# A change to a kernel

A Trainium2 kernel in raw Bass. Each change is traced through the code before it is run; then its result is given, and at the end why.

## The inputs

From the reference program:

~~~python
D_MODEL = 1024
BATCH = 1
SEQ = 2048
DEPTH = 1
CHUNK = 64
Q_BLOCK = 128
D_MIX = D_MODEL
DIFF_HEADS = 4
DIFF_QK_DIM = 64
DIFF_V_DIM = 2 * DIFF_QK_DIM
DIFF_WIDTH = DIFF_HEADS * DIFF_V_DIM
MLA_HEADS = 4
MLA_Q_RANK = 256
MLA_KV_RANK = 128
MLA_NOPE_DIM = 128
MLA_ROPE_DIM = 64
MLA_QK_DIM = MLA_NOPE_DIM + MLA_ROPE_DIM
MLA_V_DIM = 128
MLA_WIDTH = MLA_HEADS * MLA_V_DIM
ROPE_THETA = 10000.0
REL_BUCKETS = 32
REL_MAX_DIST = 128
RMS_EPS = 1e-6
NEG_INF = -1e30
COL_DIFF_Q = DIFF_HEADS * 2 * DIFF_QK_DIM
COL_DIFF_K = DIFF_HEADS * 2 * DIFF_QK_DIM
COL_DIFF_V = DIFF_WIDTH
COL_MLA_CQ = MLA_Q_RANK
COL_MLA_CKV = MLA_KV_RANK
COL_MLA_KR = MLA_ROPE_DIM
COL_GATE = D_MIX
IN_COLS = COL_DIFF_Q + COL_DIFF_K + COL_DIFF_V + COL_MLA_CQ + COL_MLA_CKV + COL_MLA_KR + COL_GATE
D_DN = 512
DN_HEADS = 4
DN_HEAD_DIM = 128
CONV_WIDTH = 4
D_ATT = 512
ATT_HEADS = 8
ATT_HEAD_DIM = 64
DILATED_PATTERNS = ((128, 1), (512, 4), (2048, 16))
N_BUCKETS = 32
MAX_DISTANCE = 2048
def setup_inputs(seed=0):
    out = dict(first_inputs(seed))
    for name, value in second_inputs(seed + 1).items():
        if name != "x":
            out[name + "_2"] = value
    return out
def setup_inputs(seed=0):
    import zlib
    import numpy as np
    out = dict(_drawn_inputs(seed))
    spreads = {}
    factors = {'rel_bias': 4.235,
     'ada_b': 4.332,
     'norm_g': 3.74,
     'diff_q_norm': 8.0,
     'diff_k_norm': 8.0,
     'diff_lambda': 8.0,
     'diff_sub_norm': 3.977,
     'mla_q_a_norm': 8.0,
     'mla_kv_a_norm': 8.0,
     'w_uq': 3.994,
     'w_uk': 4.279,
     'mla_q_norm': 8.0,
     'mla_k_norm': 8.0,
     'q_norm_w_2': 8.0,
     'k_norm_w_2': 8.0,
     'rel_bias_2': 14.494,
     'a_log_2': 3.899,
     'dt_bias_2': 3.282,
     'dn_norm_w_2': 6.566}
    for name, (base, spread) in spreads.items():
        noise = np.random.default_rng([zlib.crc32(name.encode()), seed]).standard_normal(out[name].shape)
        drawn = base * np.exp(spread * noise) if base else spread * noise
        out[name] = __import__('jax').numpy.asarray(drawn.astype(out[name].dtype))
    for name, factor in factors.items():
        out[name] = (out[name] * factor).astype(out[name].dtype)
    return out
~~~

## The kernel

This version passes the check below. Parts that the changes do not touch are left out, as marked.

~~~python
import math
from contextlib import ExitStack
import numpy as np
import concourse.bass as bass
from concourse import mybir
F32 = mybir.dt.float32
I32 = mybir.dt.int32
ALU = mybir.AluOpType
ACT = mybir.ActivationFunctionType
X_AXIS = mybir.AxisListType.X
P = 128
S = 2048
D = 1024
TILES = S // P
KD = D // P
# ... lines 16 to 18 left out
DIFF_HEADS, QK = 4, 64
MLA_HEADS, NOPE, ROPE = 4, 128, 64
MQK = NOPE + ROPE
HALF = ROPE // 2
Q_RANK, KV_RANK = 256, 128
BUCKETS = 32
BIAS_LEN = 3 * P
# ... lines 26 to 31 stand in the diff
    if isinstance(value, int) and value <= 0:
        return
    eng.wait_ge(sem, value)
# ... lines 35 to 42 left out
def is_tile(t, n):
    return isinstance(t, int) and t == n
class Chain:
    def __init__(self, eng, sem):
        self.eng, self.sem, self.base, self.count = eng, sem, 0, 0
# ... lines 48 to 58 left out
    def sb(self, name, shape, dt=F32):
        return self.ctx.enter_context(self.nc.sbuf_tensor(f"{self.name}_{name}", shape, dt))
    def ps(self, name, shape=(P, 512)):
        return self.ctx.enter_context(self.nc.psum_tensor(f"{self.name}_{name}", list(shape), F32))
    def sem(self, name):
        sem = self.ctx.enter_context(self.nc.semaphore(f"{self.name}_{name}", self.FIRST_SEM + len(self.sems)))
        self.sems.append(sem)
        return sem
# ... lines 67 to 222 left out
            link(dve.tensor_tensor(g["shift"][:, :], p_col[:, 0:KD], bcol[:, 0:KD], ALU.add))
            link(dve.tensor_tensor(scol[:, :], p_col[:, KD:2 * KD], bcol[:, KD:2 * KD], ALU.add))
            link(dve.scalar_tensor_tensor(g["gain"][:, :], scol[:, :], 1.0, gcol[:, :], ALU.add, ALU.mult))
            dve.wait_ge(s_gate, 1)
            link(dve.tensor_tensor(g["gate"][:, :], p_gate[:, :], bgate[:, :], ALU.add))
CHUNKS = {"c": (3 * 512, 448), "dq": (0, 512), "dk": (512, 512), "dv": (1024, 512),
# ... lines 229 to 231 left out
RING_NAMES = [n for n, _ in RING_ORDER]
RING = 4
def ring_slot(name, parity):
    return (len(RING_ORDER) * parity + RING_NAMES.index(name)) % RING
# ... lines 236 to 243 left out
def project_one(nc, g, a):
    with ExitStack() as ctx:
        m = Memory(nc, ctx, "p1")
        w_in = m.sb("w_in", [P, KD, IN_1])
        w_uq = m.sb("w_uq", [P, 2, MLA_HEADS * MQK])
        w_ukv = m.sb("w_ukv", [P, 2, 512])
        x_in = m.sb("x_in", [P, 2, D])
        xs = m.sb("xs", [P, 2, D])
        junk, junk_c = m.sb("junk", [P, 2, D]), m.sb("junk_c", [P, 384])
        hT = m.sb("hT", [P, 2, KD, P])
# ... lines 254 to 258 left out
        cT = m.sb("cT", [P, 3, P])
        kr = m.sb("kr", [P, 2, ROPE])
        pj = m.sb("pj", [P, 16, QK])
        sqd = m.sb("sqd", [P, 16, QK])
        pjn = m.sb("pjn", [P, 16, QK])
        qk = m.sb("qk", [P, 8, MQK])
# ... lines 265 to 278 left out
        p_x = [m.ps(f"p_x{i}", [P, 4, P]) for i in range(2)]
        ring = [m.ps(f"ring{i}") for i in range(RING)]
        p_t = [m.ps(f"p_t{i}", [P, 4, P]) for i in range(2)]
        s_w, s_g, s_x = m.sem("w"), m.sem("g"), [m.sem("x0"), m.sem("x1")]
        made = {n: m.sem("made_" + n) for n in RING_NAMES}
        used = {n: m.sem("used_" + n) for n in RING_NAMES}
        s_ssx, s_vx, s_rx, s_xs = (m.sem(x) for x in ("ssx", "vx", "rx", "xs"))
        s_xT, s_hA, s_hV = m.sem("xT"), m.sem("hA"), m.sem("hV")
        s_ssc, s_vc, s_rc = (m.sem(x) for x in ("ssc", "vc", "rc"))
        s_sqd, s_vd, s_rd, s_pjn = (m.sem(x) for x in ("sqd", "vd", "rd", "pjn"))
        s_qa, s_rot, s_sqq, s_vq, s_rq, s_qkn = (m.sem(x) for x in ("qa", "rot", "sqq", "vq", "rq", "qkn"))
        s_tm, s_te = m.sem("tm"), m.sem("te")
        o_d, o_q, o_v, o_vm, o_g = (m.sem(x) for x in ("o_d", "o_q", "o_v", "o_vm", "o_g"))
        s_sp = m.sem("sp")
# ... lines 293 to 381 left out
        def _(act):
            def stats_x(t, u):
                act.wait_ge(s_x[u], (t - u) * 8 + 16)
                wait_from(act, s_vx, t - 1)
                act.activation(junk[:, u, :], x_in[:, u, :], ACT.Square,
                               accum_out=ssx[:, u:u + 1]).then_inc(s_ssx, 1)
            def scale_x(t, u):
# ... lines 389 to 400 stand in the diff
            def body(t, u):
# ... lines 402 to 414 stand in the diff
                    act.wait_ge(made["c"], t + 1)
                    wait_from(act, s_vc, t)
                    c = ring[ring_slot("c", u)]
# ... lines 418 to 421 left out
                    wait_from(act, s_pjn, t)
                    chunk("dq", t, u, pj[:, 0:8, :].rearrange("p h d -> p (h d)"), ACT.Copy)
                    chunk("dk", t, u, pj[:, 8:16, :].rearrange("p h d -> p (h d)"), ACT.Copy)
                if not is_tile(t, 0):
                    wait_from(act, s_qkn, t - 1)
                    for j in range(2):
# ... lines 428 to 430 left out
                        act.activation(pe_raw[:, 2 * j:2 * j + 2, :], src[:, :, NOPE:MQK],
                                       ACT.Copy).then_inc(used[f"q{j}"], 1)
                    act.wait_ge(made["kn"], t)
                    act.activation(qk[:, 4:8, 0:NOPE], ring[ring_slot("kn", u)][:, :].rearrange(
                        "p (h d) -> p h d", h=4), ACT.Copy).then_inc(used["kn"], 1)
                    act.activation(pe_raw[:, 4:8, :], wide(kr[:, 1 - u, :], 1, 4), ACT.Copy).then_inc(s_qa, 1)
                    wait_from(act, o_vm, (t - 1) * 16)
                    act.wait_ge(made["vm"], t)
                    act.activation(st_vm[:, :], ring[ring_slot("vm", u)][:, :], ACT.Copy).then_inc(used["vm"], 1)
# ... lines 440 to 445 stand in the diff
            pairs(act, body)
            body(TILES, 0)
        @block.tensor
        def _(pe):
            def turn_bank(t, j, srcs, ready, value):
                pe.wait_ge(ready, value)
                wait_from(pe, s_te, t * 6 + j - 1)
                for n, src in enumerate(srcs):
                    last = pe.transpose(p_t[j % 2][:, n, :], src, g["ident"][:, :])
                last.then_inc(s_tm, 1)
            def free(name, t):
                other, tile = ring_before(name, t)
                wait_from(pe, used[other], tile + 1)
            def chunk(name, t, u):
                lo, n = CHUNKS[name]
                free(name, t)
                for k in range(KD):
# ... lines 463 to 511 stand in the diff
        def _(dve):
            def variance(dst, src, n, done):
                return dve.tensor_scalar(dst, src, 1.0 / n, EPS, ALU.mult, ALU.add).then_inc(done, 1)
            def evacuate(t, j, parts, stored=None, count=0):
# ... lines 516 to 518 left out
                for dst, src, gain in parts:
                    last = dve.tensor_scalar(dst, src, gain, None, ALU.mult)
                last.then_inc(s_te, 1)
# ... lines 522 to 539 stand in the diff
                    evacuate(t - 1, 1, [(st_d[:, 0], p_t[1][:, :, :], gq_d[:, 0:1])], o_d, 32)
                    evacuate(t - 1, 2, [(st_d[:, 1], p_t[0][:, :, :], gk_ds[:, 0:1])], o_d, 32)
                if not is_tile(t, TILES):
                    c = ring[ring_slot("c", u)]
# ... lines 544 to 558 left out
                if not is_tile(t, 0):
# ... lines 560 to 575 left out
                    dve.wait_ge(s_rq, t)
# ... lines 577 to 582 stand in the diff
                                        (st_p[:, 2:4], p_t[1][:, 2:4, :], gk_p[:, 0:1])], o_q, 64)
# ... lines 584 to 590 left out
def attention(nc, g, a, kind):
    diff = kind == "d"
# ... lines 593 to 604 left out
    with ExitStack() as ctx:
        m = Memory(nc, ctx, "a" + kind)
        qT, kT, v = (m.sb(x, [P, 2, S]) for x in ("qT", "kT", "v"))
# ... lines 608 to 610 left out
        else:
            bias = m.sb("bias", [P, DIFF_HEADS, 2 * P])
# ... lines 613 to 624 left out
        s_ld = [m.sem("ld0"), m.sem("ld1")]
        s_bias, s_mask, s_head, s_st = m.sem("bias"), m.sem("mask"), m.sem("head"), [m.sem("st0"), m.sem("st1")]
# ... lines 627 to 632 stand in the diff
            sp.wait_ge(s_oe, units * (h + 1) + 2)
            col0 = (0 if diff else 512) + P * h
# ... lines 635 to 637 left out
        def _(sp):
# ... lines 639 to 644 left out
            for h in range(4):
# ... lines 646 to 648 left out
                for dst, src in ((qT, "qT"), (kT, "kT")):
                    sp.dma_start(dst[:, u, :], a[src + ("_d" if diff else "_n")][h]).then_inc(s_ld[u], 16)
                sp.dma_start(v[:, u, :].rearrange("p (t d) -> p t d", d=P),
                             a["v_" + ("d" if diff else "m")][:, bass.ts(h, P)].rearrange(
                                 "(t p) d -> p t d", p=P)).then_inc(s_ld[u], 16)
                if not diff:
# ... lines 655 to 666 stand in the diff
                    body(j, u, j * 2 + u)
        @block.gpsimd
        def _(pool):
            if not diff:
# ... lines 671 to 673 left out
            else:
                pool.wait_ge(s_bias, 16 * DIFF_HEADS)
                pool.memset(bias[0:CHUNK, :, P + CHUNK:2 * P], NEG).then_inc(s_mask, 1)
# ... lines 677 to 776 left out
        def _(dve):
# ... lines 778 to 783 left out
            def head(j, u, h):
                adds = [0]
                def maximum(n, c):
                    i = ORDER[n]
                    for k in range(groups(i)):
# ... lines 789 to 792 left out
                        lo = max(0, (i - 1 if diff else i) * P - 512 * k)
                        if lo < keys:
                            first = 512 * k + lo - (i - 1) * P
# ... lines 796 to 845 left out
            ADDS = sum(maps * ((2 if i and i % GROUP == 0 else 1) if diff else 1) for i in ORDER)
            heads(dve, head)
def output(nc, g, a, layer):
# ... lines 849 to 855 stand in the diff
        if not first:
# ... lines 857 to 864 left out
        p_x = [[m.ps(f"p_x{i}{j}", [P, 4, P]) for i in range(2)] for j in range(2)]
        p_y = [m.ps(f"p_y{i}", [P, D]) for i in range(2)]
        s_w, s_sub, s_ld, s_x = m.sem("w"), m.sem("sub"), [m.sem("ld0"), m.sem("ld1")], [m.sem("x0"), m.sem("x1")]
        s_subs, s_sq, s_gs, s_ss, s_var, s_rs, s_nrm, s_mix = (
            m.sem(x) for x in ("subs", "sq", "gs", "ss", "var", "rs", "nrm", "mix"))
# ... lines 870 to 876 stand in the diff
        LOADS = 2 if first else 5
        @block.sync
        def _(sp):
            passed = lambda: sp.sem_inc(s_sub2, 1)
            def load(t, u):
                rows = bass.ds(t * P, P)
                if first:
                    sp.dma_start(raw[:, u, :], src[rows, :]).then_inc(s_ld[u], 16)
                    sp.dma_start(gate[:, u, :], a["g_1"][rows, :]).then_inc(s_ld[u], 16)
                else:
                    sp.dma_start(raw[:, u, 0:512], src[rows, 0:512]).then_inc(s_ld[u], 16)
                    sp.dma_start(gate[:, u, 512:D], a["gas"][rows, :]).then_inc(s_ld[u], 16)
                    for n in range(3):
                        sp.dma_start(ua[:, u, n, :, :].rearrange("p h x -> p (h x)"),
                                     a["u_att"][n, rows, :]).then_inc(s_ld[u], 16)
# ... lines 892 to 896 left out
# ... lines 897 to 907 stand in the diff
                    passed()
                    load(t + 2, u)
                if not isinstance(t, int) or 1 <= t < TILES - 1:
# ... lines 911 to 915 left out
# ... lines 916 to 922 stand in the diff
# ... lines 923 to 967 left out
        def _(pe):
            def turn(t, u):
# ... lines 970 to 972 left out
                for half, evacuated in ((0, s_eA), (1, s_eV)):
                    wait_from(pe, evacuated, t - 1)
                    for n in range(4):
                        last = pe.transpose(p_x[u][half][:, n, :], raw[:, u, bass.ts(4 * half + n, P)],
# ... lines 977 to 983 stand in the diff
# ... lines 984 to 986 left out
                for j in range(2):
                    for k in range(KD):
# ... lines 989 to 1049 left out
NAMES_2 = list(CHUNKS_2)
RING_2 = 3
# ... lines 1052 to 1054 left out
TURNS_2 = 8
# ... lines 1056 to 1062 stand in the diff
        ssx, vx, rx = m.sb("ssx", [P, 2]), m.sb("vx", [P, 2]), m.sb("rx", [P, 2])
        ssd, vd, rd = m.sb("ssd", [P, 16]), m.sb("vd", [P, 16]), m.sb("rd", [P, 16])
        norm = m.sb("norm", [P, KD])
        cw = m.sb("cw", [P, TAPS, CH])
        ct = m.sb("ct", [P, CONV])
        cc = m.sb("cc", [P, CH, P + TAPS - 1])
        y = m.sb("y", [P, CH, P])
        pj = m.sb("pj", [P, 16, QK])
        sqd = m.sb("sqd", [P, 16, QK])
        pjn = m.sb("pjn", [P, 16, QK])
        st_a = m.sb("st_a", [P, 2, 4, P])
        st_dn = m.sb("st_dn", [P, CONV])
        st_v, st_z, st_g = (m.sb(x, [P, 512]) for x in ("st_v", "st_z", "st_g"))
        gq, gk, gqs = m.sb("gq", [P, 1]), m.sb("gk", [P, 1]), m.sb("gqs", [P, 1])
        p_x = [m.ps(f"p_x{i}", [P, 4, P]) for i in range(2)]
        ring = [m.ps(f"ring{i}") for i in range(RING_2)]
        p_t = [m.ps(f"p_t{i}", [P, 4, P]) for i in range(2)]
        s_g, s_x = m.sem("g"), [m.sem("x0"), m.sem("x1")]
        made = {n: m.sem("made_" + n) for n in NAMES_2}
        used = {n: m.sem("used_" + n) for n in NAMES_2}
        s_ssx, s_vx, s_rx, s_xs = (m.sem(x) for x in ("ssx", "vx", "rx", "xs"))
        s_xT, s_hA, s_hV = m.sem("xT"), m.sem("hA"), m.sem("hV")
        s_sqd, s_vd, s_rd, s_pjn = (m.sem(x) for x in ("sqd", "vd", "rd", "pjn"))
        s_tm, s_te, s_tap, s_tail, s_silu = (m.sem(x) for x in ("tm", "te", "tap", "tail", "silu"))
        o_a, o_dn, o_v, o_z, o_g = (m.sem(x) for x in ("o_a", "o_dn", "o_v", "o_z", "o_g"))
        s_sp, s_red, s_gs = m.sem("sp"), m.sem("red"), m.sem("gs")
# ... lines 1089 to 1150 left out
        def _(act):
            def stats_x(t, u):
                act.wait_ge(s_x[u], (t - u) * 8 + 16)
                wait_from(act, s_vx, t)
                act.activation(junk[:, :], x_in[:, u, :], ACT.Square,
                               accum_out=ssx[:, u:u + 1]).then_inc(s_ssx, 1)
# ... lines 1157 to 1166 stand in the diff
                act.activation(dst, ring[NAMES_2.index(name) % RING_2][:, 0:n], func).then_inc(used[name], 1)
            def body(t, u):
# ... lines 1169 to 1180 stand in the diff
                    wait_from(act, s_tm, (t - 1) * TURNS_2 + 3)
                    for n in range(3):
                        chunk(f"cv{n}", t, ct[:, bass.ts(n, 512)], ACT.Copy)
                    wait_from(act, s_pjn, t)
                    wait_from(act, s_sqd, t)
                    chunk("aq", t, pj[:, 0:8, :].rearrange("p h d -> p (h d)"), ACT.Copy)
                    chunk("ak", t, pj[:, 8:16, :].rearrange("p h d -> p (h d)"), ACT.Copy)
                if not is_tile(t, 0):
                    act.wait_ge(s_tap, t * TAPS)
                    act.activation(y[:, :, :], y[:, :, :], ACT.Silu).then_inc(s_silu, 1)
# ... lines 1191 to 1196 stand in the diff
                    chunk("ga", t, st_g[:, :], ACT.Silu)
                    chunk("ba", t, g["ba"][:, bass.ds(t, 1), :].rearrange("p o n -> p (o n)"), ACT.Copy)
# ... lines 1199 to 1201 left out
        def _(pe):
            def turn_bank(t, j, srcs, ready, value):
                pe.wait_ge(ready, value)
                wait_from(pe, s_te, t * TURNS_2 + j - 1)
                for n, src in enumerate(srcs):
                    last = pe.transpose(p_t[j % 2][:, n, :], src, g["ident"][:, :])
                last.then_inc(s_tm, 1)
            def chunk(name, t, u):
                lo, n = CHUNKS_2[name]
                at = NAMES_2.index(name)
# ... lines 1212 to 1244 stand in the diff
        def _(dve):
            def evacuate(t, j, dst, gain=None, stored=None, count=0):
# ... lines 1247 to 1250 left out
                if gain is None:
                    dve.tensor_copy(dst, src).then_inc(s_te, 1)
                else:
                    dve.tensor_scalar(dst, src, gain, None, ALU.mult).then_inc(s_te, 1)
            dve.memset(cc[:, :, 0:TAPS - 1], 0.0).then_inc(s_tail, 1)
# ... lines 1256 to 1274 stand in the diff
                        evacuate(t - 1, j, cc[:, 4 * j:4 * j + 4, TAPS - 1:])
                    evacuate(t - 1, 3, st_a[:, 0], gqs[:, 0:1], o_a, 32)
                    evacuate(t - 1, 4, st_a[:, 1], gk[:, 0:1], o_a, 32)
                    dve.wait_ge(s_te, (t - 1) * TURNS_2 + 3)
# ... lines 1279 to 1291 left out
                if not is_tile(t, TILES):
# ... lines 1293 to 1295 left out
                    dve.wait_ge(s_red, t + 1)
# ... lines 1297 to 1302 stand in the diff
                        evacuate(t - 1, j, dst, None, o_dn, 16)
# ... lines 1304 to 1308 left out
def delta(nc, g, a):
    with ExitStack() as ctx:
        m = Memory(nc, ctx, "dn")
        H = DN_HEADS
# ... lines 1313 to 1323 left out
        kn, kb, qn, qd, gcw = (sm(x, H, P) for x in ("kn", "kb", "qn", "qd", "gcw"))
# ... lines 1325 to 1334 left out
        p_tb, p_u, p_t1, p_x, p_xt, p_w, p_o, p_s = (m.ps(x, [P, H, P]) for x in (
# ... lines 1336 to 1342 stand in the diff
        (s_A, s_AT, s_QK, s_a1, s_x0, s_atd, s_qks, s_atm, s_t1, s_t1e, s_xm, s_x, s_u, s_wm, s_uv, s_wT) = (
            m.sem(x) for x in ("A", "AT", "QK", "a1", "x0", "atd", "qks", "atm", "t1", "t1e", "xm", "x", "u",
# ... lines 1345 to 1351 left out
        at = lambda ap, t: ap[:, bass.ds(t, 1), :].rearrange("p o h -> p (o h)")
        heads = lambda ap: ap.rearrange("p (h d) -> p h d", d=P)
# ... lines 1354 to 1356 left out
        def _(sp):
            passed = lambda: sp.sem_inc(s_sp, 1)
            def load(t, u):
                sp.dma_start(qkv[:, u, :], a["dn_tok"][bass.ds(t * P, P), :]).then_inc(s_ld[u], 16)
            load(0, 0)
            load(1, 1)
            sp.dma_start(masks[:, :, :], a["delta_masks"].rearrange("n p x -> p n x")).then_inc(s_c, 16)
# ... lines 1364 to 1369 stand in the diff
                    passed()
# ... lines 1371 to 1373 left out
                if full(t):
# ... lines 1375 to 1377 left out
                    sp.dma_start(zs[:, u, :], a["zs"][bass.ds(t * P, P), :]).then_inc(s_lz[u], 16)
# ... lines 1379 to 1382 left out
                                 y[:, :, :].rearrange("p h d -> p (h d)")).then_inc(o_y, 16)
# ... lines 1384 to 1389 stand in the diff
                pool.wait_ge(s_ld[u], (t - u) * 8 + 16)
                wait_from(pool, s_ss, t)
                qk = heads(qkv[:, u, 0:1024])
                pool.tensor_tensor(sqk[:, :, :], qk, qk, ALU.mult).then_inc(s_sqk, 1)
# ... lines 1394 to 1632 left out
        def _(dve):
            link = Chain(dve, s_ch)
            dve.wait_ge(s_c, 16 * CONSTS)
            link(dve.tensor_tensor(xa[:, :, :], g["ba"][:, :, H:2 * H], wide(dtb[:, :], 1, TILES), ALU.add))
# ... lines 1637 to 1732 left out
            def output(t):
                dve.wait_ge(s_in, t + 1)
                dve.wait_ge(s_oi, t + 1)
                wait_from(dve, s_on, t)
                dve.tensor_tensor(oo[:, :, :], oi[:, :, :], p_w[:, :, :], ALU.add).then_inc(s_o, 1)
# ... lines 1738 to 1790 left out
RUNS = [(0, True, TILES - 1, 1), (0, False, 1, 1), (1, True, 4, 3), (1, False, 4, 1), (2, False, 16, 1)]
# ... lines 1792 to 1798 stand in the diff
        probs = m.sb("probs", [P, HALVES, PER_HALF, 2 * P])
        pT = m.sb("pT", [P, HALVES, PER_HALF, 2 * P])
        stat = m.sb("stat", [P, HALVES, PER_HALF, 2])
        ost = m.sb("ost", [P, HALVES, PER_HALF, ROW])
# ... lines 1803 to 1809 stand in the diff
        s_qs, s_S, s_add, s_ng, s_exp, s_T, s_eA, s_eV, s_st, s_O, s_o, s_out = (two(x) for x in (
            "qs", "S", "add", "ng", "exp", "T", "eA", "eV", "st", "O", "o", "out"))
        s_sp, s_pp, s_gp = m.sem("sp"), m.sem("pp"), m.sem("gp")
# ... lines 1813 to 1828 left out
        def run_all(eng, turn, before=None, each=None):
# ... lines 1830 to 1848 left out
        HEAD_OF_SLOT = [0, 2, 1, 3]
# ... lines 1850 to 1857 stand in the diff
                r = DILATIONS[pattern]
                for n in range(TILES // r) if r > 1 else [0]:
                    src = a["av"].rearrange("(n p) d -> p n d", p=P) if r == 1 else \
                        a["av"][n * P * r:(n + 1) * P * r, :].rearrange("(p r) d -> p r d", r=r)
# ... lines 1862 to 1942 left out
        def _(act):
            def turn(run, own, last, nxt, seq):
                K = P * keys(run)
                for hh in range(HALVES):
# ... lines 1947 to 1950 left out
                    if own is not None:
# ... lines 1952 to 1954 left out
                        for h in range(PER_HALF):
                            last_e = act.activation(probs[:, hh, h, 0:K], p_s[hh][:, h, 0:K], ACT.Exp,
                                                    bias=stat[:, hh, HEAD_OF_SLOT[h], 1:2],
# ... lines 1958 to 1988 left out
# ... lines 1989 to 1995 stand in the diff
                r, back = DILATIONS[RUNS[run][0]], int(RUNS[run][1])
                n, rho = place(run, *own)
                for hh in range(HALVES):
# ... lines 1999 to 2001 left out
                    pool.tensor_copy(ks[:, hh, :, 0:P * keys(run)],
                                     tokens(kT[:, 2 * hh:2 * hh + 2, :], r, n, rho, back)).then_inc(s_qs[hh], 1)
            run_all(pool, turn)
def constants():
# ... lines 2006 to 2018 left out
    at = np.arange(BIAS_LEN)
# ... lines 2020 to 2058 left out
def program(nc, a):
    for name, shape in SCRATCH.items():
        a[name] = nc.dram_tensor(name, shape, F32).ap()
    with ExitStack() as ctx:
        keep = {"ident": [P, P], "neghalf": [P, 32], "shift": [P, KD], "gain": [P, KD], "gate": [P, D],
                "neglam": [P, 1], "ba": [P, TILES, 8]}
        g = {n: ctx.enter_context(nc.sbuf_tensor(n + "_keep", s, F32)) for n, s in keep.items()}
        with nc.sbuf_tensor("cos_keep", [P, TILES, HALF], F32) as g["cos"], \
                nc.sbuf_tensor("sin_keep", [P, TILES, HALF], F32) as g["sin"]:
# ... lines 2068 to 2079 stand in the diff
    import concourse.bacc as _bacc
# ... lines 2081 to 2093 left out
~~~

## The check

Each version is built for the chip and then run in the instruction-level simulator with its race detector on. The run must end, and the outputs must be finite and agree with the reference within bounds. A version can fail by a data race, a semaphore race, a deadlock, NaN or inf, wrong values, a read of memory that it has not written, or a refusal by the build. The simulator fills memory that was never written with NaN and refuses most reads of bytes that still belong to an earlier tile.

## Change 1, to the kernel above

~~~diff
--- before.py
+++ after.py
@@ -26,6 +26,7 @@
 LAM_INIT = 0.8 - 0.6 * math.exp(-0.3 * 0)
 IN_1 = 3008
 IN_2 = 4104
+EARLY = 3
 ATT_HEADS = 8
 DILATIONS = (1, 4, 16)
 def wait_from(eng, sem, value):
@@ -389,12 +390,20 @@
                 act.wait_ge(s_rx, t + 1)
                 wait_from(act, s_xT, (t - 1) * 2)
                 act.activation(xs[:, u, :], x_in[:, u, :], ACT.Copy, scale=rx[:, u:u + 1]).then_inc(s_xs, 1)
+            def half_h(t, u):
+                act.wait_ge(s_xT, t * 2 + 1)
+                wait_from(act, made["g1"], t - 1)
+                for k in range(4):
+                    last = act.activation(hT[:, u, k, :], p_x[0][:, k, :], ACT.Identity,
+                                          scale=g["gain"][:, k:k + 1], bias=g["shift"][:, k:k + 1])
+                last.then_inc(s_hA, 1)
             stats_x(0, 0)
             scale_x(0, 0)
             act.wait_ge(s_g, 16 * len(gains))
             act.activation(gq_ns[:, :], gq_n[:, :], ACT.Copy, scale=MQK ** -0.5)
             act.activation(gq_ps[:, :], gq_p[:, :], ACT.Copy, scale=MQK ** -0.5)
             act.activation(gk_ds[:, :], gk_d[:, :], ACT.Copy, scale=QK ** -0.5).then_inc(s_gs, 1)
+            half_h(0, 0)
             def chunk(name, t, u, dst, func):
                 act.wait_ge(made[name], t + 1)
                 act.activation(dst, ring[ring_slot(name, u)][:, 0:512], func).then_inc(used[name], 1)
@@ -402,13 +411,6 @@
                 more = not isinstance(t, int) or t + 1 < TILES
                 if more:
                     stats_x(t + 1, 1 - u)
-                if not is_tile(t, TILES):
-                    act.wait_ge(s_xT, t * 2 + 1)
-                    wait_from(act, made["g1"], t - 1)
-                    for k in range(4):
-                        last = act.activation(hT[:, u, k, :], p_x[0][:, k, :], ACT.Identity,
-                                              scale=g["gain"][:, k:k + 1], bias=g["shift"][:, k:k + 1])
-                    last.then_inc(s_hA, 1)
                 if more:
                     scale_x(t + 1, 1 - u)
                 if not is_tile(t, TILES):
@@ -440,6 +442,8 @@
                 if not is_tile(t, TILES):
                     wait_from(act, o_v, t * 16)
                     chunk("dv", t, u, st_v[:, :], ACT.Copy)
+                    if more:
+                        half_h(t + 1, 1 - u)
                     wait_from(act, o_g, t * 16)
                     chunk("g0", t, u, st_g[:, 0:512], ACT.Silu)
                     chunk("g1", t, u, st_g[:, 512:D], ACT.Silu)
@@ -463,49 +467,63 @@
                     last = pe.matmul(ring[ring_slot(name, u)][:, 0:n], hT[:, u, k, :], w_in[:, k, lo:lo + n],
                                      start=(k == 0), stop=(k == KD - 1))
                 last.then_inc(made[name], 1)
+            def turn_x(t, u):
+                pe.wait_ge(s_xs, t + 1)
+                for half, evacuated in ((0, s_hA), (1, s_hV)):
+                    wait_from(pe, evacuated, t)
+                    for n in range(4):
+                        k = 4 * half + n
+                        last = pe.transpose(p_x[half][:, n, :], xs[:, u, bass.ts(k, P)], g["ident"][:, :])
+                    last.then_inc(s_xT, 1)
+            def turn_heads(t, j):
+                turn_bank(t, j, [pjn[:, 8 * (j - 1) + 2 * n:8 * (j - 1) + 2 * n + 2, :].rearrange(
+                    "p c d -> p (c d)") for n in range(4)], s_pjn, t + 1)
+            def latents(t, turn_of, u):
+                pe.wait_ge(s_te, t * 6 + 1)
+                for j in range(2):
+                    free(f"q{j}", turn_of)
+                    for k in range(2):
+                        last = pe.matmul(ring[ring_slot(f"q{j}", u)][:, 0:384], cT[:, k, :],
+                                         w_uq[:, k, 384 * j:384 * j + 384], start=(k == 0), stop=(k == 1))
+                    last.then_inc(made[f"q{j}"], 1)
+                for n, name in enumerate(("kn", "vm")):
+                    free(name, turn_of)
+                    pe.matmul(ring[ring_slot(name, u)][:, :], cT[:, 2, :], w_ukv[:, n, :],
+                              start=True, stop=True).then_inc(made[name], 1)
+            turn_x(0, 0)
             def body(t, u):
-                main = not is_tile(t, TILES)
-                if main:
-                    pe.wait_ge(s_xs, t + 1)
-                    for half, evacuated in ((0, s_hA), (1, s_hV)):
-                        wait_from(pe, evacuated, t)
-                        for n in range(4):
-                            k = 4 * half + n
-                            last = pe.transpose(p_x[half][:, n, :], xs[:, u, bass.ts(k, P)], g["ident"][:, :])
-                        last.then_inc(s_xT, 1)
-                if not is_tile(t, 0):
+                main, behind = not is_tile(t, TILES), not is_tile(t, 0)
+                if behind:
                     turn_bank(t - 1, 0, [cn[:, bass.ts(n, P)] for n in range(3)], used["c"], t)
-                    for j in (1, 2):
-                        heads = [pjn[:, 8 * (j - 1) + 2 * n:8 * (j - 1) + 2 * n + 2, :].rearrange(
-                            "p c d -> p (c d)") for n in range(4)]
-                        turn_bank(t - 1, j, heads, s_pjn, t)
                 if main:
                     pe.wait_ge(s_hA, t + 1)
                     pe.wait_ge(s_hV, t + 1)
                     if is_tile(t, 0):
                         pe.wait_ge(s_w, 16 * W_DMAS)
-                    for name in ("c", "dq", "dk"):
-                        chunk(name, t, u)
-                if not is_tile(t, 0):
-                    pe.wait_ge(s_te, (t - 1) * 6 + 1)
-                    for j in range(2):
-                        free(f"q{j}", t)
-                        for k in range(2):
-                            last = pe.matmul(ring[ring_slot(f"q{j}", u)][:, 0:384], cT[:, k, :],
-                                             w_uq[:, k, 384 * j:384 * j + 384], start=(k == 0), stop=(k == 1))
-                        last.then_inc(made[f"q{j}"], 1)
-                    for n, name in enumerate(("kn", "vm")):
-                        free(name, t)
-                        pe.matmul(ring[ring_slot(name, u)][:, :], cT[:, 2, :], w_ukv[:, n, :],
-                                  start=True, stop=True).then_inc(made[name], 1)
+                    chunk("c", t, u)
+                if behind:
+                    turn_heads(t - 1, 1)
                 if main:
-                    for name in ("dv", "g0", "g1"):
-                        chunk(name, t, u)
-                if not is_tile(t, 0):
+                    chunk("dq", t, u)
+                if behind:
+                    turn_heads(t - 1, 2)
+                if main:
+                    chunk("dk", t, u)
+                if behind:
+                    latents(t - 1, t, u)
+                if main:
+                    chunk("dv", t, u)
+                    if not is_tile(t, TILES - 1):
+                        turn_x(t + 1, 1 - u)
+                    chunk("g0", t, u)
+                if behind:
                     for j, h0 in ((3, 0), (4, 4)):
                         turn_bank(t - 1, j, [qkn_n[:, h0 + n, :] for n in range(4)], s_qkn, t)
+                if main:
+                    chunk("g1", t, u)
+                if behind:
                     turn_bank(t - 1, 5, [qkn_p[:, 2 * n:2 * n + 2, :].rearrange("p h d -> p (h d)")
-                                           for n in range(4)], s_qkn, t)
+                                         for n in range(4)], s_qkn, t)
             pairs(pe, body)
             body(TILES, 0)
         @block.vector
@@ -522,18 +540,20 @@
             dve.wait_ge(s_ssx, 1)
             variance(vx[:, 0:1], ssx[:, 0:1], D, s_vx)
             dve.wait_ge(s_gs, 1)
+            def half_h(t, u):
+                dve.wait_ge(s_xT, t * 2 + 2)
+                wait_from(dve, made["g1"], t - 1)
+                for k in range(4, 8):
+                    last = dve.tensor_scalar(hT[:, u, k, :], p_x[1][:, k - 4, :], g["gain"][:, k:k + 1],
+                                             g["shift"][:, k:k + 1], ALU.mult, ALU.add)
+                last.then_inc(s_hV, 1)
+            half_h(0, 0)
             def body(t, u):
-                if not isinstance(t, int) or t + 1 < TILES:
+                more = not isinstance(t, int) or t + 1 < TILES
+                if more:
                     dve.wait_ge(s_ssx, t + 2)
                     wait_from(dve, s_rx, t)
                     variance(vx[:, 1 - u:2 - u], ssx[:, 1 - u:2 - u], D, s_vx)
-                if not is_tile(t, TILES):
-                    dve.wait_ge(s_xT, t * 2 + 2)
-                    wait_from(dve, made["g1"], t - 1)
-                    for k in range(4, 8):
-                        last = dve.tensor_scalar(hT[:, u, k, :], p_x[1][:, k - 4, :], g["gain"][:, k:k + 1],
-                                                 g["shift"][:, k:k + 1], ALU.mult, ALU.add)
-                    last.then_inc(s_hV, 1)
                 if not is_tile(t, 0):
                     evacuate(t - 1, 0, [(cT[:, n, :], p_t[0][:, n, :], gain) for n, gain in enumerate(
                         (g_cq[:, 0:1], g_cq[:, 1:2], g_ckv[:, 0:1]))])
@@ -577,6 +597,9 @@
                     dve.tensor_tensor(qkn_n[:, :, :], qk[:, :, 0:NOPE], wide(rq[:, :], 2, NOPE), ALU.mult)
                     dve.tensor_tensor(qkn_p[:, :, :], qk[:, :, NOPE:MQK], wide(rq[:, :], 2, ROPE),
                                       ALU.mult).then_inc(s_qkn, 1)
+                if more:
+                    half_h(t + 1, 1 - u)
+                if not is_tile(t, 0):
                     evacuate(t - 1, 3, [(st_n[:, 0], p_t[1][:, :, :], gq_ns[:, 0:1])], o_q, 64)
                     evacuate(t - 1, 4, [(st_n[:, 1], p_t[0][:, :, :], gk_n[:, 0:1])], o_q, 64)
                     evacuate(t - 1, 5, [(st_p[:, 0:2], p_t[1][:, 0:2, :], gq_ps[:, 0:1]),
@@ -627,6 +650,7 @@
         s_made, s_exp, s_add, s_mp, s_nm = (m.sem(x) for x in ("made", "exp", "add", "mp", "nm"))
         s_ls, s_rl, s_ratio, s_coef, s_comb = (m.sem(x) for x in ("ls", "rl", "ratio", "coef", "comb"))
         s_tm, s_te, s_pv, s_oe = m.sem("tm"), [m.sem("te0"), m.sem("te1")], m.sem("pv"), m.sem("oe")
+        s_next = m.sem("next")
         LOADS = 3 if diff else 5
         block = m.block()
         def store_head(sp, h):
@@ -655,12 +679,19 @@
                     for dst, src in ((qp, "qT_p"), (kp, "kT_p")):
                         half = bass.ts(u, ROPE)
                         sp.dma_start(dst[half, :], a[src][h // 2, half, :]).then_inc(s_ld[u], 16)
+                if not diff and h == 1:
+                    for k in range(KD):
+                        sp.dma_start(g["w_out"][:, k, :], a["w_out"][0, bass.ts(k, P), :]).then_inc(s_next, 16)
+                    for k in range(EARLY):
+                        sp.dma_start(g["w_in_2a"][:, k, :], a["w_in_2"][0, bass.ts(k, P), :]).then_inc(s_next, 16)
                 if h >= 2:
                     store_head(sp, h - 2)
             for h in (2, 3):
                 store_head(sp, h)
             for u in range(2):
                 sp.wait_ge(s_st[u], 16 * 3)
+            if not diff:
+                sp.wait_ge(s_next, 16 * (KD + EARLY))
         def heads(eng, body):
             with eng.Fori(0, 2) as j:
                 for u in range(2):
@@ -849,7 +880,7 @@
     first = layer == 1
     with ExitStack() as ctx:
         m = Memory(nc, ctx, f"o{layer}")
-        w = m.sb("w", [P, KD, D])
+        w = g["w_out"] if first else m.sb("w", [P, KD, D])
         raw, gate, xin = m.sb("raw", [P, 2, D]), m.sb("gate", [P, 2, D]), m.sb("xin", [P, 2, D])
         sub, subs = m.sb("sub", [P, P]), m.sb("subs", [P, P])
         sq = m.sb("sq", [P, 512])
@@ -870,7 +901,6 @@
         s_lat, s_T, s_eA, s_eV, s_y, s_gt, s_res = (m.sem(x) for x in ("lat", "T", "eA", "eV", "y", "gt", "res"))
         s_out, s_sub2, s_next = [m.sem("out0"), m.sem("out1")], m.sem("passed"), m.sem("next")
         block = m.block()
-        w_dram = a["w_out" if first else "w_out_2"]
         src = a["attn" if first else "mix_2"]
         x_src = a["x"][0] if first else a["x1"]
         dst = a["x1"] if first else a["out"][0]
@@ -897,11 +927,12 @@
             load_x(1, 1)
             if first:
                 sp.dma_start(sub[:, :], a["diff_sub_norm"][0].partition_broadcast(P)).then_inc(s_sub, 16)
-            for k in range(KD):
-                sp.dma_start(w[:, k, :], w_dram[0, bass.ts(k, P), :]).then_inc(s_w, 16)
-            if first:
+                for k in range(EARLY, KD):
+                    sp.dma_start(g["w_in_2b"][:, k - EARLY, :],
+                                 a["w_in_2"][0, bass.ts(k, P), :]).then_inc(s_next, 16)
+            else:
                 for k in range(KD):
-                    sp.dma_start(g["w_in_2"][:, k, :], a["w_in_2"][0, bass.ts(k, P), :]).then_inc(s_next, 16)
+                    sp.dma_start(w[:, k, :], a["w_out_2"][0, bass.ts(k, P), :]).then_inc(s_w, 16)
             def body(t, u):
                 if not isinstance(t, int) or t + 2 < TILES:
                     sp.wait_ge(s_T, t * 2 + 2)
@@ -916,7 +947,7 @@
                 sp.dma_start(dst[bass.ds(t * P, P), :], xin[:, u, :]).then_inc(s_out[u], 16)
             pairs(sp, body)
             if first:
-                sp.wait_ge(s_next, 16 * KD)
+                sp.wait_ge(s_next, 16 * (KD - EARLY))
             for u in range(2):
                 sp.wait_ge(s_out[u], 16 * TILES // 2)
         @block.gpsimd
@@ -977,7 +1008,8 @@
                                             g["ident"][:, :])
                     last.then_inc(s_T, 1)
             turn(0, 0)
-            pe.wait_ge(s_w, 16 * KD)
+            if not first:
+                pe.wait_ge(s_w, 16 * KD)
             def body(t, u):
                 if not isinstance(t, int) or t + 1 < TILES:
                     turn(t + 1, 1 - u)
@@ -1056,7 +1088,7 @@
 def project_two(nc, g, a):
     with ExitStack() as ctx:
         m = Memory(nc, ctx, "p2")
-        w_in = g["w_in_2"]
+        w_in = lambda k: g["w_in_2a"][:, k, :] if k < EARLY else g["w_in_2b"][:, k - EARLY, :]
         x_in = m.sb("x_in", [P, 2, D])
         junk = m.sb("junk", [P, D])
         hT = m.sb("hT", [P, 2, KD, P])
@@ -1157,10 +1189,17 @@
             def scale_x(t, u):
                 act.wait_ge(s_rx, t + 1)
                 act.activation(x_in[:, u, :], x_in[:, u, :], ACT.Copy, scale=rx[:, u:u + 1]).then_inc(s_xs, 1)
+            def half_h(t, u):
+                act.wait_ge(s_xT, t * 2 + 1)
+                wait_from(act, made["ba"], t - 1)
+                for k in range(4):
+                    last = act.activation(hT[:, u, k, :], p_x[0][:, k, :], ACT.Copy, scale=norm[:, k:k + 1])
+                last.then_inc(s_hA, 1)
             stats_x(0, 0)
             scale_x(0, 0)
             act.wait_ge(s_g, 16 * len(gains))
             act.activation(gqs[:, :], gq[:, :], ACT.Copy, scale=QK ** -0.5).then_inc(s_gs, 1)
+            half_h(0, 0)
             def chunk(name, t, dst, func):
                 act.wait_ge(made[name], t + 1)
                 n = CHUNKS_2[name][1]
@@ -1169,12 +1208,6 @@
                 more = not isinstance(t, int) or t + 1 < TILES
                 if more:
                     stats_x(t + 1, 1 - u)
-                if not is_tile(t, TILES):
-                    act.wait_ge(s_xT, t * 2 + 1)
-                    wait_from(act, made["ba"], t - 1)
-                    for k in range(4):
-                        last = act.activation(hT[:, u, k, :], p_x[0][:, k, :], ACT.Copy, scale=norm[:, k:k + 1])
-                    last.then_inc(s_hA, 1)
                 if more:
                     scale_x(t + 1, 1 - u)
                 if not is_tile(t, TILES):
@@ -1191,6 +1224,8 @@
                 if not is_tile(t, TILES):
                     wait_from(act, o_v, t * 16)
                     chunk("av", t, st_v[:, :], ACT.Copy)
+                    if more:
+                        half_h(t + 1, 1 - u)
                     wait_from(act, o_z, t * 16)
                     chunk("z", t, st_z[:, :], ACT.Silu)
                     wait_from(act, o_g, t * 16)
@@ -1212,33 +1247,39 @@
                 before = at - RING_2
                 wait_from(pe, used[NAMES_2[before]], t + 1 if before >= 0 else t)
                 for k in range(KD):
-                    last = pe.matmul(ring[at % RING_2][:, 0:n], hT[:, u, k, :], w_in[:, k, lo:lo + n],
+                    last = pe.matmul(ring[at % RING_2][:, 0:n], hT[:, u, k, :], w_in(k)[:, lo:lo + n],
                                      start=(k == 0), stop=(k == KD - 1))
                 last.then_inc(made[name], 1)
+            def turn_x(t, u):
+                pe.wait_ge(s_xs, t + 1)
+                for half, evacuated in ((0, s_hA), (1, s_hV)):
+                    wait_from(pe, evacuated, t)
+                    for n in range(4):
+                        k = 4 * half + n
+                        last = pe.transpose(p_x[half][:, n, :], x_in[:, u, bass.ts(k, P)], g["ident"][:, :])
+                    last.then_inc(s_xT, 1)
+            def turn_back(t, j):
+                if j < 3:
+                    turn_bank(t, j, [ct[:, bass.ts(4 * j + n, P)] for n in range(4)], used[f"cv{j}"], t + 1)
+                elif j < 5:
+                    turn_bank(t, j, [pjn[:, 8 * (j - 3) + 2 * n:8 * (j - 3) + 2 * n + 2, :].rearrange(
+                        "p c d -> p (c d)") for n in range(4)], s_pjn, t + 1)
+                else:
+                    turn_bank(t, j, [y[:, 4 * (j - 5) + n, :] for n in range(4)], s_silu, t + 1)
+            AFTER = {"cv0": (0,), "cv1": (1, 2), "cv2": (3,), "aq": (4,), "av": (5,), "z": (6,), "ga": (7,)}
+            turn_x(0, 0)
             def body(t, u):
-                main = not is_tile(t, TILES)
-                if main:
-                    pe.wait_ge(s_xs, t + 1)
-                    for half, evacuated in ((0, s_hA), (1, s_hV)):
-                        wait_from(pe, evacuated, t)
-                        for n in range(4):
-                            k = 4 * half + n
-                            last = pe.transpose(p_x[half][:, n, :], x_in[:, u, bass.ts(k, P)], g["ident"][:, :])
-                        last.then_inc(s_xT, 1)
-                if not is_tile(t, 0):
-                    for j in range(3):
-                        turn_bank(t - 1, j, [ct[:, bass.ts(4 * j + n, P)] for n in range(4)], used[f"cv{j}"], t)
-                    for j in (3, 4):
-                        turn_bank(t - 1, j, [pjn[:, 8 * (j - 3) + 2 * n:8 * (j - 3) + 2 * n + 2, :].rearrange(
-                            "p c d -> p (c d)") for n in range(4)], s_pjn, t)
-                if main:
-                    pe.wait_ge(s_hA, t + 1)
-                    pe.wait_ge(s_hV, t + 1)
-                    for name in NAMES_2:
+                for name in NAMES_2:
+                    if not is_tile(t, TILES):
+                        if name == "cv0":
+                            pe.wait_ge(s_hA, t + 1)
+                            pe.wait_ge(s_hV, t + 1)
                         chunk(name, t, u)
-                if not is_tile(t, 0):
-                    for j in range(5, 8):
-                        turn_bank(t - 1, j, [y[:, 4 * (j - 5) + n, :] for n in range(4)], s_silu, t)
+                        if name == "av" and not is_tile(t, TILES - 1):
+                            turn_x(t + 1, 1 - u)
+                    if not is_tile(t, 0):
+                        for j in AFTER.get(name, ()):
+                            turn_back(t - 1, j)
             pairs(pe, body)
             body(TILES, 0)
         @block.vector
@@ -1256,19 +1297,20 @@
             dve.wait_ge(s_ssx, 1)
             dve.tensor_scalar(vx[:, 0:1], ssx[:, 0:1], 1.0 / D, EPS, ALU.mult, ALU.add).then_inc(s_vx, 1)
             dve.wait_ge(s_gs, 1)
+            def half_h(t, u):
+                dve.wait_ge(s_xT, t * 2 + 2)
+                wait_from(dve, made["ba"], t - 1)
+                for k in range(4, 8):
+                    last = dve.tensor_scalar(hT[:, u, k, :], p_x[1][:, k - 4, :], norm[:, k:k + 1], None,
+                                             ALU.mult)
+                last.then_inc(s_hV, 1)
+            half_h(0, 0)
             def body(t, u):
                 if not isinstance(t, int) or t + 1 < TILES:
                     dve.wait_ge(s_ssx, t + 2)
                     wait_from(dve, s_rx, t)
                     dve.tensor_scalar(vx[:, 1 - u:2 - u], ssx[:, 1 - u:2 - u], 1.0 / D, EPS,
                                       ALU.mult, ALU.add).then_inc(s_vx, 1)
-                if not is_tile(t, TILES):
-                    dve.wait_ge(s_xT, t * 2 + 2)
-                    wait_from(dve, made["ba"], t - 1)
-                    for k in range(4, 8):
-                        last = dve.tensor_scalar(hT[:, u, k, :], p_x[1][:, k - 4, :], norm[:, k:k + 1], None,
-                                                 ALU.mult)
-                    last.then_inc(s_hV, 1)
                 if not is_tile(t, 0):
                     dve.wait_ge(s_tail, t)
                     for j in range(3):
@@ -1297,6 +1339,8 @@
                     dve.tensor_scalar(vd[:, :], ssd[:, :], 1.0 / QK, EPS, ALU.mult, ALU.add).then_inc(s_vd, 1)
                     dve.wait_ge(s_rd, t + 1)
                     dve.tensor_tensor(pjn[:, :, :], pj[:, :, :], wide(rd[:, :], 2, QK), ALU.mult).then_inc(s_pjn, 1)
+                if not isinstance(t, int) or t + 1 < TILES:
+                    half_h(t + 1, 1 - u)
                 if not is_tile(t, 0):
                     for j in range(5, 8):
                         dst = st_dn[:, bass.ts(j - 5, 512)].rearrange("p (c d) -> p c d", c=4)
@@ -1336,7 +1380,7 @@
             "p_tb", "p_u", "p_t1", "p_x", "p_xt", "p_w", "p_o", "p_s"))
         (s_gsel, s_c, s_ch, s_exp1, s_gd, s_gc, s_gcs, s_gl, s_gls, s_tab, s_sp, s_S, s_z) = (m.sem(x) for x in (
             "gsel", "c", "ch", "exp1", "gd", "gc", "gcs", "gl", "gls", "tab", "sp", "S", "z"))
-        s_ld, s_lz = [m.sem("ld0"), m.sem("ld1")], [m.sem("lz0"), m.sem("lz1")]
+        s_ld, s_lz, s_next = [m.sem("ld0"), m.sem("ld1")], [m.sem("lz0"), m.sem("lz1")], m.sem("next")
         (s_sqk, s_ss, s_va, s_rn, s_cf, s_cf2, s_ew, s_ewp, s_gcw, s_R, s_tmp, s_dec, s_tb, s_tbe) = (
             m.sem(x) for x in ("sqk", "ss", "va", "rn", "cf", "cf2", "ew", "ewp", "gcw", "R", "tmp", "dec",
                                "tb", "tbe"))
@@ -1364,6 +1408,8 @@
             sp.dma_start(dtb[:, :], a["dt_bias_2"][0].partition_broadcast(P)).then_inc(s_c, 16)
             sp.dma_start(alog[:, :], a["a_log_2"][0].partition_broadcast(P)).then_inc(s_c, 16)
             sp.dma_start(nw[:, :], a["dn_norm_w_2"][0].partition_broadcast(P)).then_inc(s_c, 16)
+            for name in ("aq", "ak"):
+                sp.dma_start(g[name][:, :, :], a[name].rearrange("c p s -> p c s")).then_inc(s_next, 16)
             def body(t, u):
                 if exists(t + 2):
                     sp.wait_ge(s_ew, t * 2 + 2)
@@ -1384,6 +1430,7 @@
             pairs(sp, body)
             body(TILES, 0)
             sp.wait_ge(o_y, 16 * TILES)
+            sp.wait_ge(s_next, 32)
         @block.gpsimd
         def _(pool):
             def squares(t, u):
@@ -1792,7 +1839,7 @@
 def dilated(nc, g, a):
     with ExitStack() as ctx:
         m = Memory(nc, ctx, "da")
-        qT, kT = m.sb("qT", [P, 4, S]), m.sb("kT", [P, 4, S])
+        qT, kT = g["aq"], g["ak"]
         v = m.sb("v", [P, 2, TILES, 512])
         bias = m.sb("bias", [P, 2, ATT_HEADS, 2 * P])
         qs, ks = m.sb("qs", [P, HALVES, 2, P]), m.sb("ks", [P, HALVES, 2, 2 * P])
@@ -1803,7 +1850,6 @@
         p_s = [m.ps(f"p_s{i}", [P, PER_HALF, 2 * P]) for i in range(HALVES)]
         p_t = m.ps("p_t", [P, PER_HALF, 2 * P])
         p_o = [m.ps(f"p_o{i}", [P, PER_HALF, ATT_DIM]) for i in range(HALVES)]
-        s_qk = m.sem("qk")
         s_v = [m.sem(f"v{i}") for i in range(3)]
         s_b = [m.sem(f"b{i}") for i in range(3)]
         two = lambda name: [m.sem(f"{name}{i}") for i in range(HALVES)]
@@ -1850,8 +1896,6 @@
         @block.sync
         def _(sp):
             passed = lambda: sp.sem_inc(s_sp, 1)
-            sp.dma_start(qT[:, :, :], a["aq"].rearrange("c p s -> p c s")).then_inc(s_qk, 16)
-            sp.dma_start(kT[:, :, :], a["ak"].rearrange("c p s -> p c s")).then_inc(s_qk, 16)
             rows = a["bias_rows"].rearrange("n p l -> n (p l)")
             L = BIAS_LEN - 1
             def load(pattern):
@@ -1989,7 +2033,6 @@
         @block.gpsimd
         def _(pool):
             passed = lambda: pool.sem_inc(s_gp, 1)
-            pool.wait_ge(s_qk, 32)
             def turn(run, own, last, nxt, seq):
                 if own is None:
                     return
@@ -2068,12 +2111,16 @@
             setup(nc, g, a)
             project_one(nc, g, a)
         attention(nc, g, a, "d")
-        attention(nc, g, a, "m")
-        with nc.sbuf_tensor("w_in_2_keep", [P, KD, IN_2], F32) as g["w_in_2"]:
-            output(nc, g, a, 1)
+        with nc.sbuf_tensor("w_in_2a_keep", [P, EARLY, IN_2], F32) as g["w_in_2a"]:
+            with nc.sbuf_tensor("w_out_keep", [P, KD, D], F32) as g["w_out"]:
+                attention(nc, g, a, "m")
+                with nc.sbuf_tensor("w_in_2b_o", [P, KD - EARLY, IN_2], F32) as g["w_in_2b"]:
+                    output(nc, g, a, 1)
             project_two(nc, g, a)
-        delta(nc, g, a)
-        dilated(nc, g, a)
+        with nc.sbuf_tensor("aq_keep", [P, 4, S], F32) as g["aq"], \
+                nc.sbuf_tensor("ak_keep", [P, 4, S], F32) as g["ak"]:
+            delta(nc, g, a)
+            dilated(nc, g, a)
         output(nc, g, a, 2)
 def kernel(**inputs):
     import numpy as _np
~~~

### Trace

1. Hunks in order.
- `EARLY = 3`.
- `project_one`: ACT and DVE `half_h` for tile t+1 move into body t; PE `turn_x`, `turn_heads` and `latents` are interleaved with the chunks (banks `p_x`, `p_t`, `ring`; sems `s_xT`, `s_hA`, `s_hV`, `s_tm`, `s_te`).
- `attention`: new `s_next`; kind "m" loads `g["w_out"]` and `g["w_in_2a"]`.
- `output`: layer 1 takes `g["w_out"]`, loads `g["w_in_2b"]` and drops the `s_w` wait.
- `project_two`: `w_in` becomes a lambda over 2a/2b, with the same reordering.
- `delta`: loads `g["aq"]`, `g["ak"]`. `dilated`: uses them, and `s_qk` is removed.
- `program`: new `with` scopes.

2. `project_one`, start. Could `half_h(0, 0)` wait for a transpose that is never issued? PE issues `turn_x(0, 0)` before its body. It needs `s_xs >= 1`, which ACT's `scale_x(0, 0)` gives before `half_h`. The waits on `s_hA` and `s_hV` have value 0 and are skipped. `s_xT` reaches 1, then 2, and both halves run. Body 0 on PE waits `s_hA >= 1` and `s_hV >= 1`, which those two halves give.

3. `project_one`, body t. `turn_x(t+1)` follows "dv" and waits `s_xs >= t+2`, which ACT's `scale_x(t+1)` raises early in body t. It also waits `s_hA`, `s_hV >= t+1`, raised in body t-1. ACT's `half_h(t+1)` waits `s_xT >= 2t+3` and `made["g1"] >= t`. That second wait covers `hT[:, 1-u]`, last read by tile t-1. DVE's half sits before `evacuate(t-1, 3..5)`. PE's turn 3 follows `turn_x(t+1)` and "g0", so no cycle passes through it. At t = 15, `more` is false and `turn_x` is skipped on all three engines. `latents(t-1, t, u)` waits `s_te >= (t-1)*6+1`, the old value. This closes.

4. `attention` "m". Who fills `g["w_out"]`? At h == 1, 8 + 3 DMAs raise `s_next` by 16 each, and SP ends with `sp.wait_ge(s_next, 16 * (KD + EARLY))` = 176, exactly the total. The Trainium skill's DMA page says that only the full increment means all data landed. `output(1)` follows in a later block, so its missing `s_w` wait is covered by the SP wait, given the join at the block's end, which is not printed. Both destinations are allocated outside `attention`, so its own tensors do not overlay them.

5. `output(1)`. Rows k = 3..7 go to `g["w_in_2b"][:, 0..4]`; 5 DMAs make 80, and the wait is `16 * (KD - EARLY)` = 80. Space is 2a (49,248 bytes) + 2b (82,080) = 131,328, the size of the old `w_in_2`; `w` (32,768) only moves. No growth. In layer 2, `w` is loaded locally with 8 DMAs and PE waits 128.

6. `project_two` schedule. PE issues cv0..ba with turns of t-1 between them. ACT waits `s_tm >= (t-1)*8+3` before the cv copies; PE reaches turn 2 after "cv1", whose ring slot depends on a previous-tile use. "aq" needs `used["cv0"]`, which ACT gives next. Turn 4 follows "aq"; DVE's taps follow its evacuation; ACT's Silu follows the taps; turn 5 follows "av" and `turn_x(t+1)`. Turn 6 needs evacuation 5, after DVE's `half_h(t+1)`, whose `s_xT` PE has already raised. No cycle in the printed lines.

7. `project_two` weights. The lambda reads `g["w_in_2b"][:, k - EARLY, :]` for k = 3..7. Is that tensor still allocated? The scopes are:
`with nc.sbuf_tensor("w_in_2b_o", ...) as g["w_in_2b"]:` → `output(nc, g, a, 1)`, and then, two levels out, `project_two(nc, g, a)`.
Both the 2b context and the `w_out` context have closed; only 2a is live. The dictionary still holds the handle, but its bytes are free. Before the change, `project_two` stood inside the `w_in_2_keep` scope.

8. Is 2b reloaded or reallocated? The hunk in `project_two` replaces only the `w_in` line, and the old function took `g["w_in_2"]` as already loaded. The unprinted lines are unchanged, so they cannot name 2b.

9. Do new tensors cover it? With B the end of the small keep tensors and contexts nested as a stack, 2a is B..B+49,248, `w_out` runs to B+82,016, and 2b to B+164,096. `project_two` allocates from B+49,248. Offsets from there: `x_in` 0, `junk` 8,192, `hT` 12,288, stats, `norm` and `cw` to about 20,920, `ct` to 27,064, `cc` to 33,352, `y` to 39,496, `pj` to 43,592, `sqd` to 47,688, `pjn` to 51,784, `st_a` to 55,880, `st_dn` to 62,024, the three stages to 68,168. 2b begins at 32,768. The tail of `cc` and all of `y`, `pj`, `sqd`, `pjn` and the stage tensors lie over its rows k = 3, 4 and part of k = 5 (16,416 bytes each). Padding shifts this by some tens of bytes, not by 35 KB.

10. Are those accesses ordered? In body 0, ACT's `chunk("z", ...)` writes `st_z` after `made["z"]`, while PE goes on to "ga", whose matmuls read 2b for every k ≥ 3. In body 1, DVE's taps write `y` and `evacuate` writes `st_a` while PE runs later chunks over 2b. The semaphores (`made`, `used`, `s_tm`, `s_te`) order ring banks, `p_t` and the stages' own readers; none makes ACT or DVE wait for a weight read. The stage tensors span wide weight columns: `y` about 146..1,682 of row 3, `pj` about 1,682..2,706, so chunk after chunk is hit. The architecture page of the Trainium skill calls unsynchronised concurrent access to one memory a real hazard, since the engines are independent. From tile 1 on the weights are overwritten, so results would be wrong too.

11. `delta` and `dilated`. `s_next` gets 2 × 16 and SP waits 32 inside `delta`, before `dilated` reads, so removing `s_qk` is covered. `aq` and `ak` are written to DRAM by `project_two`, earlier. They add 65,536 bytes during `delta`, whose total cannot be formed from the printed lines; the same holds for `attention` "m" with 82,016 bytes added.

12. Weighing. The released `w_in_2b` is the fault that the printed lines establish. The simulator would first meet PE weight reads against ACT, DVE or DMA accesses to the overlaid tensors with no ordering, so a data race is forecast. Wrong values would follow, and a build refusal (space) is the lesser alternative.

Verdict before the run: it fails with a data race (chance of passing: 4 in 100).

### Result

The version read memory that it had not written, or went out of bounds.

~~~text
RuntimeError: Attempt to read data for sbuf tensor w_in_2b_o (id: 128) accessed memory that's potentially conflicting with
  - p2_cc (line 61, 
~~~

## Trying a fix

Step 7 found the closed scope and step 9 the overlay: the read of `w_in_2b_o` meets `p2_cc`, whose tail lies there; the message is cut after `line 61`. A repair can keep 2b live without growth; `w_out`, then dead, can hold 32,768 bytes of `project_two`'s tensors.

~~~diff
--- before.py
+++ after.py
@@ -1090,7 +1090,7 @@
         m = Memory(nc, ctx, "p2")
         w_in = lambda k: g["w_in_2a"][:, k, :] if k < EARLY else g["w_in_2b"][:, k - EARLY, :]
-        x_in = m.sb("x_in", [P, 2, D])
-        junk = m.sb("junk", [P, D])
-        hT = m.sb("hT", [P, 2, KD, P])
+        x_in = g["w_out"][:, 0:2, :]
+        junk = g["w_out"][:, 2, :]
+        hT = g["w_out"][:, 3:5, :].rearrange("p u (k d) -> p u k d", d=P)
         ssx, vx, rx = m.sb("ssx", [P, 2]), m.sb("vx", [P, 2]), m.sb("rx", [P, 2])
         ssd, vd, rd = m.sb("ssd", [P, 16]), m.sb("vd", [P, 16]), m.sb("rd", [P, 16])
@@ -1100,7 +1100,7 @@
         cc = m.sb("cc", [P, CH, P + TAPS - 1])
         y = m.sb("y", [P, CH, P])
-        pj = m.sb("pj", [P, 16, QK])
-        sqd = m.sb("sqd", [P, 16, QK])
-        pjn = m.sb("pjn", [P, 16, QK])
+        pj = g["w_out"][:, 5, :].rearrange("p (h d) -> p h d", d=QK)
+        sqd = g["w_out"][:, 6, :].rearrange("p (h d) -> p h d", d=QK)
+        pjn = g["w_out"][:, 7, :].rearrange("p (h d) -> p h d", d=QK)
         st_a = m.sb("st_a", [P, 2, 4, P])
         st_dn = m.sb("st_dn", [P, CONV])
@@ -2117,5 +2117,5 @@
                 with nc.sbuf_tensor("w_in_2b_o", [P, KD - EARLY, IN_2], F32) as g["w_in_2b"]:
                     output(nc, g, a, 1)
-            project_two(nc, g, a)
+                    project_two(nc, g, a)
         with nc.sbuf_tensor("aq_keep", [P, 4, S], F32) as g["aq"], \
                 nc.sbuf_tensor("ak_keep", [P, 4, S], F32) as g["ak"]:
~~~

The weights stay allocated through every read, and the last reader of `w_out` precedes `project_two`. Six tensors take its eight rows exactly, so about 199,500 bytes plus the small keeps are live, as in the kernel before the change; without the views some 232,000 would exceed the usable space. The views are disjoint. The risks are a left-out line that needs a tensor handle, and a fault further on in the reordered schedule or in `delta`; both seem minor. Chance of passing: 83 in 100.

The patched version passed the check.

The run confirms that keeping `w_in_2b` allocated through `project_two` cures the refused read, and that the six views fit and are accepted; it was not run on a chip. No order is added, and the early loads stay. `w_out`'s bytes stay taken during `project_two`, and the views drop the separate tensor names. The printed lines show no other handle used outside its scope. The reordered schedule and the `delta` loads passed only together. That `project_two` writes the views only after layer 1's last reads of `w_out` rests on the join at the block's end, which is not printed.

## Why change 1 failed

A tensor's bytes belong to it only inside its `with` scope; the simulator refuses most reads through its handle once another tensor has written them. Before the change, `w_in_2_keep` enclosed `project_two`.

A chip would be harmed too (not run): `dve.memset(cc[:, :, 0:TAPS - 1], 0.0)` zeroes weight bytes at about offset 32,828, and later writes replace more.

The trace in hindsight. Steps 7 to 9 reached the cause, and their offsets recount correctly. Step 12 went wrong: "a data race is forecast". It assumed that unordered engine accesses would be met first, and never weighed the stated refusal of a read of bytes that belong to another tile. That refusal needs no race: the first read of `g["w_in_2b"]` likely already meets it.

Step 10 also began too late. It says "From tile 1 on the weights are overwritten" and starts with `st_z`. The printed `dve.memset(cc[:, :, 0:TAPS - 1], 0.0)` stands before the body. The last of the 12 blocks of `cc` starts at 27,064 + 11 × 524 = 32,828, which is 60 bytes into `w_in_2b`, so, without padding, columns 15 to 17 of the k = 3 row are zeroed. That write precedes `half_h(0, 0)` on the DVE, whose `s_hV` PE awaits before "cv0". This pair is ordered, so it is overwritten data and no race. Step 10 is also too broad where it says "none makes ACT or DVE wait for a weight read". ACT's wait on `made[name]` comes after that chunk's weight reads; what it does not wait for are the reads of the later chunks.

Step 6 also misplaces a wait: "Turn 6 needs evacuation 5" is false. `wait_from(pe, s_te, t * TURNS_2 + j - 1)` with j = 6 asks for five evacuations of that tile, 0 to 4, which the DVE makes before `half_h(t + 1)`; it is turn 7 that needs evacuation 5. The finding of no cycle is not changed by this. Step 3 has a slip of the same kind: `turn_x` is PE's alone, and what ACT and DVE skip at t = 15 is `half_h`.

To carry over. When a change moves or splits a kept tensor's `with` scope, check that every access through its handle runs inside that scope. If it does not, the simulator's refusal of a read from bytes now owned by another tensor can come ahead of a race over them, as it did here.
